# A change to a kernel

A Trainium2 kernel in raw Bass. Each change is traced through the code before it is run; then its result is given, and at the end why.

## The inputs

From the reference program:

~~~python
D_MODEL = 1024
BATCH = 1
SEQ = 1024
DEPTH = 1
GRID_W = 64
CTX_LEN = 256
EPS = 1e-6
CONV_CH = 256
CONV_WIDTH = 31
GDN_HEADS = 4
GDN_DK = 64
GDN_DV = 64
GDN_WIDTH = GDN_HEADS * GDN_DV
GDN_QKV = 2 * GDN_HEADS * GDN_DK + GDN_WIDTH
SHORT_CONV = 5
GDN_CHUNK = 64
HEAD_DIM = 64
ATTN_Q_HEADS = 8
ATTN_KV_HEADS = 2
ATTN_GROUP = ATTN_Q_HEADS // ATTN_KV_HEADS
ATTN_WIDTH = ATTN_Q_HEADS * HEAD_DIM
Q_BLOCK = 128
ROPE_THETA = 10000.0
MIX_WIDTH = CONV_CH + GDN_WIDTH + ATTN_WIDTH
N_GROUPS = 4
EXPERTS_PER_GROUP = 8
N_EXPERTS = N_GROUPS * EXPERTS_PER_GROUP
TOP_K = 2
D_EXPERT = 512
MOE_BLOCK = 128
IN_SIZES = (GDN_QKV, 2 * GDN_HEADS, 2 * GDN_HEADS,
            ATTN_KV_HEADS * HEAD_DIM, ATTN_KV_HEADS * HEAD_DIM,
            CONV_CH, CONV_CH, GDN_WIDTH, ATTN_WIDTH)
CTX_STATE_COLS = GDN_QKV + 4 * GDN_HEADS + 2 * ATTN_KV_HEADS * HEAD_DIM
D_IN = CTX_STATE_COLS + 2 * CONV_CH + GDN_WIDTH + ATTN_WIDTH
kernel_name = "hybrid_conv_deltanet_gqa_hmoe_dit"
~~~

The reference program's inputs, by name, type and shape:

~~~text
x: float32 [1, 1024, 1024]
c: float32 [1, 1024]
ctx: float32 [1, 256, 1024]
c_ctx: float32 [1024]
mod_w: float32 [1, 1024, 6144]
mod_b: float32 [1, 6144]
norm1_g: float32 [1, 1024]
norm2_g: float32 [1, 1024]
w_in: float32 [1, 1024, 2320]
conv_dw_w: float32 [1, 31, 256]
conv_dw_b: float32 [1, 256]
conv_ln_g: float32 [1, 256]
conv_ln_b: float32 [1, 256]
conv_pw_w: float32 [1, 256, 256]
conv_pw_b: float32 [1, 256]
gdn_conv_w: float32 [1, 5, 768]
gdn_a_log: float32 [1, 2, 4]
gdn_dt_bias: float32 [1, 2, 4]
gdn_norm_g: float32 [1, 64]
attn_q_norm_g: float32 [1, 64]
attn_k_norm_g: float32 [1, 64]
w_out: float32 [1, 1024, 1024]
router_group_w: float32 [1, 1024, 4]
router_group_b: float32 [1, 4]
router_expert_w: float32 [1, 1024, 32]
router_expert_b: float32 [1, 32]
expert_w_gate: float32 [1, 32, 1024, 512]
expert_w_up: float32 [1, 32, 1024, 512]
expert_w_down: float32 [1, 32, 512, 1024]
final_norm_g: float32 [1024]
~~~

## The kernel

This version passes the check below. Parts that the changes do not touch are left out, as marked.

~~~python
from contextlib import ExitStack
import concourse.bass as bass
from concourse import mybir
F32 = mybir.dt.float32
F32R = mybir.dt.float32r
I32 = mybir.dt.int32
U32 = mybir.dt.uint32
ALU = mybir.AluOpType
ACT = mybir.ActivationFunctionType
AX = mybir.AxisListType
P = 128
D = 1024
KT = D // P
L, LC = 1024, 256
NT, NCT = L // P, LC // P
TA = NT + NCT
TOK = L + LC
# ... lines 18 to 21 left out
NE, NG, EPG, FE = 32, 4, 8, 512
# ... lines 23 to 25 left out
def constants():
# ... lines 27 to 34 left out
    cst = np.concatenate([np.asarray(m, np.float32) for m in wide_masks + narrow], axis=1)
    row = np.repeat(np.arange(L // 64), 64).astype(np.float32)
    col = (np.arange(L) % 64).astype(np.float32)
    inv = (10000.0 ** (-np.arange(16, dtype=np.float32) / 16)).astype(np.float32)
    ang = np.stack([row[:, None] * inv, col[:, None] * inv], axis=1)
    cos = np.cos(ang).astype(np.float32)
    sin = np.sin(ang).astype(np.float32)
    ctab = np.stack([cos, cos], axis=2).reshape(L, 64)
    stab = np.stack([-sin, sin], axis=2).reshape(L, 64)
    rope = np.concatenate([ctab, stab], axis=1).astype(np.float32)
# ... lines 45 to 47 left out
def trunk(nc, x, c, ctx_in, c_ctx, mod_w, mod_b, norm1_g, norm2_g, w_in,
# ... lines 49 to 51 left out
          expert_w_gate, expert_w_up, expert_w_down, final_norm_g, cst, rope, out):
    ctx = ExitStack()
    with ctx:
        live = []
        def sem(name):
            live.append(nc.alloc_semaphore(name))
            return live[-1]
# ... lines 59 to 66 left out
        psum = ctx.enter_context(nc.psum_tensor("psum", [P, 8, 512], F32))
        def at(kb, *dims, dt=F32):
            n = 1
            for d in dims:
                n *= d
            o = int(kb * 256)
            v = arena[:, o:o + n] if o < CUT else small[:, o - CUT:o - CUT + n]
            if dt != F32:
                v = v.bitcast(dt)
            if len(dims) == 2:
                v = v.rearrange("p (a b) -> p a b", a=dims[0])
            elif len(dims) == 3:
                v = v.rearrange("p (a b c) -> p a b c", a=dims[0], b=dims[1])
            elif len(dims) == 4:
                v = v.rearrange("p (a b c d) -> p a b c d", a=dims[0], b=dims[1], c=dims[2])
            return v
# ... lines 83 to 94 left out
        def drow(v, n=P):
            return v.flatten().partition_broadcast(n)
# ... lines 97 to 103 left out
        cvg = at(186.25, 2, L + CW - 1)
# ... lines 105 to 115 left out
        epst = at(o + .5, 1)
        ropet, cacc, kn = at(149, NT, P), at(131, 2, L), at(51, TA, KVH, HD)
        ktmp, qtmp = at(56, TA, KVH, HD), [at(59, QH, HD), at(61, QH, HD)]
        sqc, lstd = at(141, 2, 2, 512), [at(141, 512), at(145, 512)]
        mean_w, ones = at(63, P), at(63.5, HD)
        ssh, rsh, eps_h = at(88.5, 96), at(89, 96), at(89.5, 2)
        wtap_r = at(186.25 + 15 / 256, 1024)
        sacc = at(201, 1284)
        dwT, gwT = at(206.125, 2, CW), at(206.375, 6, SW)
        ccol = at(206.5, 4, 2)
# ... lines 126 to 132 stand in the diff
        s_w12, s_w12b, s_wkv, s_w3, s_modb = sem("s_w12"), sem("s_w12b"), sem("s_wkv"), sem("s_w3"), sem("s_modb")
        s_ring = [sem(f"s_ring{i}") for i in range(3)]
        s_pads, s_cs = sem("s_pads"), sem("s_cs")
        s_slice, s_modrow, s_cols, s_colv = sem("s_slice"), sem("s_modrow"), sem("s_cols"), sem("s_colv")
        s_gates = sem("s_gates")
        s_ssq, s_std, s_rstd, s_xn = sem("s_ssq"), sem("s_std"), sem("s_rstd"), sem("s_xn")
        s_pj, s_pja, s_pjd = sem("s_pj"), sem("s_pja"), sem("s_pjd")
        s_tap, s_tapt, s_tapv, s_col, s_gain, s_rope = (sem("s_" + n) for n in ("tap", "tapt", "tapv", "col", "gain", "rope"))
        s_pad2, s_sc, s_silu, s_conv = (sem("s_" + n) for n in ("pad2", "sc", "silu", "conv"))
        s_kv, s_ssk, s_stdk, s_kn = (sem("s_" + n) for n in ("kv", "ssk", "stdk", "kn"))
        s_sqp, s_ssq2, s_std2, s_rec, s_vq, s_pq = (sem("s_" + n) for n in ("sqp", "ssq2", "std2", "rec", "vq", "pq"))
        s_ones, s_mean, s_xc, s_sqc, s_var, s_lstd, s_lrec, s_ln, s_hc = (
            sem("s_" + n) for n in ("ones", "mean", "xc", "sqc", "var", "lstd", "lrec", "ln", "hc"))
        qn = qtok.rearrange("p t (h d) -> p t h d", d=HD)
        idr = at_r("ident_r", 88, P)
        attnT, convT = at(17, 4, L), at(33, 2, L)
        zero_one = at(154.625, 2)
        kTh = at_r("kTh", 64, KVH, TOK)
        kTl = at_r("kTl", 74, KVH, TOK)
        pT = at(90, 8, 512)
        acc = at(106, 2, 2, 512)
        inv = at(14, 512)
        q_hl = [at_r(f"q_hl{i}", kb, 4, P) for i, kb in enumerate((84, 86, 57, 55))]
# ... lines 156 to 167 stand in the diff
        s2_pwm, s2_out, s2_ev = sem("s2_pwm"), sem("s2_out"), sem("s2_ev")
        SPLIT_DVE = 2
        JOBS, PAIRS = 2 * QH, QH
        KTL = TA
        KCH = [(0, 512), (512, 512), (1024, 256)]
        MISC = 3
        GROUPS = [(0, 2), (2, 4), (6, 4)]
# ... lines 175 to 200 left out
        def evac_jobs(eng, me, n0, n1):
            for n in range(n0, n1):
# ... lines 203 to 210 left out
                if kind == "xT":
                    a0, na = GROUPS[i]
                    w = 1 if i == 0 else 0
                    dst, src = hT[:, j, a0 * P:(a0 + na) * P], b[:, 0:na * P]
                    if e == "A":
                        nc.scalar.activation(dst, src, ACT.Identity, bias=colB1[:, j, w:w + 1],
                                             scale=colA1[:, j, w:w + 1]).then_inc(done, 1)
                    else:
                        nc.vector.tensor_scalar(dst, src, colA1[:, j, w:w + 1], colB1[:, j, w:w + 1],
# ... lines 220 to 231 left out
                if kind == "qkv":
                    t0, nt = CHUNKS[j]
                    o = 2 + t0 + (4 if j else 0)
                    dst, src = qkvT[:, i, o:o + nt], b[:, 0:nt]
                elif kind == "kv":
                    nc.scalar.activation(ab[:, i, :], b[:, 0:16], ACT.Copy)
                    dst, src = kvtok[:, i, :], b[:, 16:272]
# ... lines 239 to 241 left out
                elif kind == "q":
# ... lines 243 to 245 left out
                    dst, src = qtok[:, i, :], b
                if e == "A":
                    nc.scalar.activation(dst, src, ACT.Copy).then_inc(done, 1)
                else:
                    nc.vector.tensor_copy(dst, src).then_inc(done, 1)
# ... lines 251 to 270 left out
        def conformer_step():
# ... lines 272 to 277 left out
            if j == 0:
                nc.vector.wait_ge(s_pjd, evacuated(27 + 4 * m, "D"))
                ins = nc.vector.tensor_scalar(cacc[:, m, :], cvg[:, m, 0:L], dwT[:, m, 0:1], ccol[:, 0, m:m + 1],
                                              ALU.mult, ALU.add)
            else:
                ins = nc.vector.scalar_tensor_tensor(cacc[:, m, :], cvg[:, m, j:j + L], dwT[:, m, j:j + 1],
# ... lines 284 to 286 left out
        def split_queries(eng, e, n, hi, split, before_):
            hh, h = divmod(n, QH)
            src, dst = qn[:, hh * 4:hh * 4 + 4, h, :], q_hl[n % 4]
            if n >= 4:
                eng.wait_ge(s2_row, n - 3)
            e.tensor_copy(dst[:, :, 0:64], src).then_inc(hi, 1)
            eng.wait_ge(hi, before_ + 1)
            e.tensor_tensor(dst[:, :, 64:128], src, dst[:, :, 0:64], ALU.subtract).then_inc(split, 1)
# ... lines 295 to 307 left out
        def queries(act, n):
# ... lines 309 to 311 left out
            nc.scalar.activation(qT2[n % 4], psum[:, MISC, :], ACT.Copy).then_inc(s2_qt, 1)
# ... lines 313 to 337 left out
        def row_out(act, n):
# ... lines 339 to 341 left out
            nc.scalar.activation(qTm[n % 4], psum[:, MISC, :], ACT.Copy).then_inc(s2_rowv, 1)
# ... lines 343 to 395 left out
        def _(pool):
            nc.gpsimd.memset(eps_h[:, 0:1], EPS)
            nc.gpsimd.memset(eps_h[:, 1:2], 64 * EPS)
            nc.gpsimd.memset(epst, EPS).then_inc(s_pads, 1)
            pool.wait_ge(s_tapt, 1)
            for v in (cvg[:, :, 0:15], cvg[:, :, 15 + L:30 + L]):
# ... lines 402 to 437 left out
        def _(act):
# ... lines 439 to 441 left out
            for a in range(TA):
# ... lines 443 to 447 left out
                if a in (1, 5, 9):
# ... lines 449 to 451 left out
                    nc.scalar.activation(rstd[:, a0:a0 + na], ssq[:, a0:a0 + na], ACT.Sqrt, bias=epst,
# ... lines 453 to 467 left out
            nc.scalar.activation(idr, ident, ACT.Copy).then_inc(s2_idr, 1)
            act.wait_ge(s_ssk, 1)
            nc.scalar.activation(ssh[:, 64:84], ssh[:, 64:84], ACT.Sqrt, bias=eps_h[:, 0:1], scale=1.0 / HD).then_inc(s_stdk, 1)
            def keys_out(g0):
                for g in range(g0, g0 + 3):
# ... lines 473 to 475 left out
                    nc.scalar.activation(kTh[:, v, o:o + w], psum[:, g % 3, 0:w], ACT.Copy).then_inc(s2_ktv, 1)
            for t in range(NT):
# ... lines 478 to 480 left out
                nc.scalar.activation(v, v, ACT.Sqrt, bias=eps_h[:, 1:2], scale=1.0).then_inc(s_std2, 1)
                if t == 0:
                    for hh in range(2):
                        act.wait_ge(s_var, hh + 1)
                        nc.scalar.activation(lstd[hh], psum[:, 2 * hh, :], ACT.Sqrt, bias=eps_h[:, 0:1]).then_inc(s_lstd, 1)
# ... lines 486 to 488 left out
            for m in range(2):
                nc.scalar.activation(cacc[:, m], cacc[:, m], ACT.Silu,
                                     bias=ccol[:, 2, m:m + 1], scale=ccol[:, 1, m:m + 1]).then_inc(s_hc, 1)
# ... lines 492 to 774 left out
        front.close()
        middle = ExitStack()
        b2 = middle.enter_context(nc.Block())
        def heads_of(p):
            return 2 * p, 2 * p + 1
        def order2(p, j, b):
            return 2 * KTL * p + 4 * (j // 2) + 2 * b + j % 2
# ... lines 782 to 795 stand in the diff
                        k = 2 * (KTL - 3) * p + 2 * (j - 3) + b
                        pool.wait_ge(s2_exp, order2(p, j, b) + 1)
                        if j == 3:
                            pool.wait_ge(s2_first, 2 * p + b + 1)
                        else:
                            pool.wait_ge(s2_add, k - 1)
                        nc.gpsimd.tensor_tensor(acc[:, p % 2, b], acc[:, p % 2, b], pT[:, order2(p, j, b) % 8], ALU.add
# ... lines 803 to 848 left out
        def _(act):
# ... lines 850 to 860 left out
            def raw_out(p):
                hh, m = divmod(p, QH // 2)
                act.wait_ge(s2_pv, KTL * (p + 1))
                nc.scalar.activation(attnT[:, m, hh * 512:(hh + 1) * 512], psum[:, 7, :], ACT.Copy).then_inc(s2_ev, 1)
            for p in range(PAIRS):
                more = p + 1 < PAIRS
                for jj in range(KTL // 2):
# ... lines 868 to 880 left out
                    if p < 4 and jj == 4:
                        m, hh = p % 2, p // 2
                        act.wait_ge(s2_pwm, p + 1)
                        nc.scalar.activation(convT[:, m, hh * 512:(hh + 1) * 512], psum[:, MISC, :], ACT.Identity,
                                             bias=ccol[:, 3, m:m + 1]).then_inc(s2_out, 1)
# ... lines 886 to 889 left out
        def _(pe):
# ... lines 891 to 932 left out
            pe.wait_ge(s2_pw, 16)
# ... lines 934 to 1013 left out
        gdnT = at(57, 2, L)
        low_h = nc.dram_tensor("low_blocks", (TA, P, 512), F32)
        inv_h = nc.dram_tensor("inverse_blocks", (2, 8, TA, 8 * 256), F32)
# ... lines 1017 to 1022 left out
        early_dram = nc.dram_tensor("early_out", (L, 512), F32).ap()
        third = ExitStack()
        b3 = third.enter_context(nc.Block())
        def sems(names):
            return (sem("s3_" + n) for n in names.split())
# ... lines 1028 to 1033 left out
        s3_dlow, s3_dinc, s3_G, s3_Q, s3_L, s3_PT = sems("dlow dinc G Q L PT")
        s3_low = [sem("s3_low0"), sem("s3_low1")]
        s3_sys, s3_base, s3_back, s3_inv = ([sem(f"s3_{n}{g}") for g in range(2)] for n in ("sys", "base", "back", "inv"))
# ... lines 1037 to 1039 left out
        s3_est = [sem("s3_est0"), sem("s3_est1")]
# ... lines 1041 to 1065 left out
        def inverse_in(eng, g, n):
            s0, ns = SLOTS[g]
            v = (XT_all, X_all)[n]
            for m in range(8):
                rows = bass.AP(inv_h, ((n * 8 + m) * TA + 2 * s0) * 8 * 256, [[16, 16], [256, 16 * ns], [1, 16]])
# ... lines 1071 to 1074 left out
        def _(sp):
# ... lines 1076 to 1081 left out
            def collect(t):
                g = group(t)
                sp.wait_ge(s3_low[t % 2], 16 * (t // 2 + 1))
                for n in range(8):
                    q0 = t % 2 * 64 + n * 8
                    diagonal = bass.AP(low_h, t * P * 512 + n * 16 * 512 + n % 4 * 16, [[64, 8], [512, 16], [1, 16]])
# ... lines 1088 to 1194 left out
        def _(act):
            link = [0]
            def chain(ins):
                link[0] += 1
                bump(act, s3_a, ins, link[0])
            def tokens(t):
                act.wait_ge(s3_tr, 2 * t + 1)
                nc.scalar.activation(tok[:, t, 0:2].rearrange("p a h d -> p (a h d)"), psum[:, 2 * t % 4, :], ACT.Copy
# ... lines 1203 to 1213 left out
            nc.scalar.activation(gy, gy, ACT.Ln, bias=1.0).then_inc(s3_abs, 1)
# ... lines 1215 to 1218 left out
            nc.scalar.activation(v[:, :, 0], v[:, :, 0], ACT.Sqrt, bias=e2[:, 1:2], scale=float(HD))
            nc.scalar.activation(v[:, :, 1], v[:, :, 1], ACT.Sqrt, bias=e2[:, 0:1], scale=1.0).then_inc(s3_stdn, 1)
            def transposed(t):
# ... lines 1222 to 1227 left out
                nc.scalar.activation(kqT[:, t % 2, 0:na], psum[:, 0, 0:na * P].rearrange("p (a n) -> p a n", a=na), ACT.Copy)
                nc.scalar.activation(kbT[:, t % 2], psum[:, 1, :].rearrange("p (a n) -> p a n", a=4), ACT.Copy
# ... lines 1230 to 1246 left out
            for t in range(1, TA):
                transposed(t)
                decayed(t)
                if t <= 5:
                    zeros = ident[:, 0:HD].unsqueeze(1).unsqueeze(1).broadcast_to([P, 2, 8, HD])
                    nc.scalar.activation(XT_all[:, 2 * t - 2:2 * t], zeros, ACT.Copy, scale=0.0).then_inc(s3_clear, 1)
# ... lines 1253 to 1257 left out
            def early_sums(t):
# ... lines 1259 to 1261 left out
                nc.scalar.activation(early_y[t % 2], psum[:, EARLY_BANK[t], :], ACT.Copy).then_inc(s3_ey, 1)
# ... lines 1263 to 1276 left out
            def merged(t, level):
                act.wait_ge(s3_WT, 2 * t + 1 + level)
                for c_ in range(2):
                    last = nc.scalar.activation(WT_[half(c_), t % 2], bank(4 * (t % 2) + c_)[half(c_)], ACT.Copy)
                last.then_inc(s3_WTv, 1)
            def corner(t):
                act.wait_ge(s3_R32, t + 1)
                for c_ in range(2):
                    r = slice(64 * c_ + 32, 64 * c_ + 64)
                    last = nc.scalar.activation(X_all[r, t, 4:8, 0:32], bank(4 * (t % 2) + 2 + c_)[r, 4:8, 0:32], ACT.Copy)
                last.then_inc(s3_T1, 1)
            def outputs(t):
# ... lines 1289 to 1292 left out
                for c_ in range(2):
                    last = nc.scalar.activation(wT_all[:, t, :, half(c_)], bank(b0 + c_)[:, 0:4], ACT.Copy)
                last.then_inc(s3_wv, 1)
                if lat(t):
                    act.wait_ge(s3_u, t + 1)
                    for i in range(2):
                        last = nc.scalar.activation(qgT_all[:, t - NCT, 2 * i:2 * i + 2],
                                                    psum[:, b0 + i, 256:512].rearrange("p (h n) -> p h n", h=2), ACT.Copy)
# ... lines 1301 to 1309 left out
        def _(dve):
            link = [0]
            def chain(ins):
                link[0] += 1
                bump(dve, s3_v, ins, link[0])
# ... lines 1315 to 1381 left out
            def base(g, steps):
# ... lines 1383 to 1401 left out
            for t in range(TA):
# ... lines 1403 to 1413 left out
                if t == LAST_TILE[0]:
                    base(0, range(1, 16))
# ... lines 1416 to 1440 left out
            for t in range(TA):
# ... lines 1442 to 1445 left out
                if t < 5:
                    base(1, range(1 + 3 * t, 4 + 3 * t))
        @b3.tensor
        def _(pe):
# ... lines 1450 to 1544 left out
            def blocks(b, t, lhs, rhs, which=range(8)):
                for a in which:
# ... lines 1547 to 1567 left out
            def second(t):
# ... lines 1569 to 1612 left out
            second(0)
            for t in range(TA):
# ... lines 1615 to 1618 left out
                if t + 1 < TA:
                    second(t + 1)
# ... lines 1621 to 1638 left out
        def sems4(names):
            return (sem("s4_" + n) for n in names.split())
# ... lines 1641 to 1683 left out
        def _(act):
            for i in range(4, STEPS):
                for d in range(2):
# ... lines 1687 to 1692 left out
                    nc.scalar.activation(o1s[r, i % 2].rearrange("p h n -> p (h n)"), psum[r, 4 + d, 0:256], ACT.Copy
                                         ).then_inc(s4_o1c, 1)
            act.wait_ge(s4_oss, 1)
            nc.scalar.activation(oss, oss, ACT.Sqrt, bias=epst, scale=1.0 / HD).then_inc(s4_std, 1)
            for n in range(4):
                m, hh = divmod(n, 2)
                act.wait_ge(s4_yt, n + 1)
                nc.scalar.activation(gdnT[:, m, hh * 512:(hh + 1) * 512], psum[:, n, :], ACT.Copy).then_inc(s4_yv, 1)
            for t in range(NT):
# ... lines 1702 to 1707 left out
                nc.scalar.activation(rstd[:, t:t + 1], ssq[:, t:t + 1], ACT.Sqrt, bias=epst, scale=1.0 / D
# ... lines 1709 to 1712 left out
            def chain(ins):
                link[0] += 1
                bump(dve, s4_v, ins, link[0])
# ... lines 1716 to 1849 left out
            for n in range(2 * NT):
                if n >= 4:
                    pe.wait_ge(s4_ev, n - 3)
                    pe.wait_ge(s4_early, 16)
                    sums(n)
                project(n, late_k).then_inc(s4_mm, 1)
        fourth.close()
# ... lines 1857 to 1862 stand in the diff
            return (0, P, "rank", r),
        def three_and_one(r):
            return (0, 96, "rank", r), (96, 32, "rank", 20 + r)
        def halves(r):
            return (0, 64, "rank", r), (64, 64, "rank", r + 1)
        quarters = tuple((32 * i, 32, "rank", 22 + i) for i in range(4))
        STEPS6 = [three_and_one(6), full(1), halves(12), three_and_one(7), halves(14), full(2), three_and_one(8), spill(0),
                  quarters, full(0), full(0), halves(16), three_and_one(9), halves(18), full(3), full(4),
                  three_and_one(10), halves(20), three_and_one(11), full(5)]
        NS = len(STEPS6)
        SHARED = {s for s in range(1, NS) if STEPS6[s] == STEPS6[s - 1]}
# ... lines 1874 to 1877 left out
        def first_row(s):
            _, width, kind, r = STEPS6[s][0]
            if kind == "spill":
                return LOOP_ROW + r * P
            if r == 0:
                return P if s in SHARED else 0
            return (r + 1) * P if r < 12 else (13 + (r - 12) // 2) * P if r < 22 else 18 * P
# ... lines 1885 to 1894 left out
        sel1, sel2, selS = at(169, NT, NE), at(170, NT, NE), at(171, NT, NE)
        before = at(172, NE, NT + 1)
# ... lines 1897 to 1900 left out
        rk, cap, base, diff, lim = (at(178 + .125 * i, NE) for i in range(5))
        gt, gt2, onehot = (at(179 + .125 * i, NE) for i in range(3))
        keyc, rkc, exf = at(179.5, 1), at(179.53125, 1), at(179.625, NE + 1)
        ended = at(180, NE, NE)
        blkf = at(184, NE)
        slf1, slf2 = at(184.75, NT), at(184.875, NT)
        e_row, g_row, j_row, b_row = at(186, NE), at(186.25, NE), at(186.5, 8), at(186.75, NE)
        rev_row, rev_col, e_col = at(187, NE), at(187.25, 1), at(187.3125, 1)
        rbias = at(188, NG + NE)
# ... lines 1910 to 1916 stand in the diff
        table, loop_rows, loop_mark = at(193, NB, dt=I32), at(193.5, 1, dt=I32), at(193.75, NE + 3)
        loop_zero = at(193.53125, 1, dt=I32)
        loop_y = at(193.5625, NE + 1, dt=I32)
        row_hot, blk, above = at(32, 2, NT, P), at(41, 2, NT, 2, NB), at(60.75, 2, NT, NB + 1)
# ... lines 1921 to 1928 stand in the diff
            return (sem("s5_" + n) for n in names.split())
        s5_wr, s5_early, s5_iota, s5_rows, s5_ex, s5_loop = sems5("wr early iota rows ex loop")
        s5_v, s5_t, s5_ta, s5_td = sems5("v t ta td")
        s5_lt, s5_lta, s5_ltd, s5_l, s5_le, s5_exp, s5_e2 = sems5("lt lta ltd l le exp e2")
        s5_sel, s5_rank, s5_slot, s5_ord = sems5("sel rank slot ord")
        s5_gt, s5_rk, s5_hot, s5_exf = sems5("gt rk hot exf")
        s5_xn, s5_lane, s5_tab, s5_table = sems5("xn lane tab table")
        FT = FE // P
        RING_KB = (16, 97, 113, 129, 145, 0, 32, 48, 161)
        NR = len(RING_KB)
# ... lines 1939 to 1945 stand in the diff
        done6 = {"G": s6_G, "U": s6_U, "D": s6_D}
        from6 = {"G": gw, "U": uw, "D": dw}
        order6 = []
        for s in range(NS):
            for kind, u in (("G", s), ("U", s), ("D", s - 1)):
                if u >= 0 and u not in SHARED:
                    order6 += [(kind, u, h) for h in range(WIDTH[u])]
# ... lines 1953 to 1955 left out
        LOOP_SLOT = {"G": place6["G", NS - 1, 0], "U": place6["U", NS - 1, 0], "D": place6["D", NS - 2, 0]}
        LOOP_SLOT = {kind: (slot, max(n for s_, n, _ in place6.values() if s_ == slot))
                     for kind, (slot, _, _) in LOOP_SLOT.items()}
        LAST_SLOT = len(order6) % NR, len(order6) // NR + 1, order6[-NR]
        assert LAST_SLOT[0] not in [slot for slot, _ in LOOP_SLOT.values()]
        def expert_in(sp, kind, s, h):
            slot, n, before_ = place6[kind, s, h]
            _, _, group, r = STEPS6[s][h]
            if group == "spill":
                ex = sp.value_load(spill_e[0:1, r:r + 1], min_val=0, max_val=NE - 1)
            else:
                ex = sp.value_load(exs[0:1, r:r + 1], min_val=0, max_val=NE - 1)
            if before_:
                sp.wait_ge(done6[before_[0]], last_use(before_[1]) + 1)
            sp.dma_start(ring6[slot], from6[kind][:, bass.ds(ex, 1)].rearrange("p e f -> p (e f)")).then_inc(s6_w[slot], 16)
        EARLY6 = 5
        @b5.sync
        def _(sp):
# ... lines 1974 to 1978 left out
            for t in range(NT):
                sp.dma_start(xn_dram[t * P:(t + 1) * P, :], xn[t]).then_inc(s5_xn, 16)
# ... lines 1981 to 1985 left out
        def _(pool):
# ... lines 1987 to 1992 left out
            e.memset(loop_zero, 0)
            e.memset(gpad, NEG)
            f = dict(allow_small_or_imprecise_dtypes=True)
            e.iota(e_row, [[1, NE]], base=0, channel_multiplier=0, **f)
            e.iota(g_row, [[1, NG], [0, EPG]], base=0, channel_multiplier=0, **f)
            e.iota(j_row, [[P, 8]], base=0, channel_multiplier=0, **f)
            e.iota(b_row, [[1, NE]], base=0, channel_multiplier=0, **f)
            e.iota(rev_row, [[-1, NE]], base=NE - 1, channel_multiplier=0, **f)
# ... lines 2001 to 2007 stand in the diff
            e.iota(loop_y[:, 0:1], [[0, 1]], base=first_row(NS - 1) // P, channel_multiplier=0, **f).then_inc(s5_iota, 1)
        @b5.scalar
        def _(act):
            for n in range(2 * KT):
                hh, k = divmod(n, KT)
                if k % 2 == 0:
                    act.wait_ge(s5_t, n + 1)
                    nc.scalar.activation(h2T[:, hh, k], psum[:, n % 4, :], ACT.Identity, bias=colB2[:, k:k + 1],
                                         scale=colA2[:, k:k + 1]).then_inc(s5_ta, 1)
            act.wait_ge(s5_lt, 1)
            nc.scalar.activation(lgT[0:NG + NE, 0], psum[0:NG + NE, 4, :], ACT.Copy).then_inc(s5_lta, 1)
            act.wait_ge(s5_le, 1)
            nc.scalar.activation(gexp, gexp, ACT.Exp).then_inc(s5_exp, 1)
# ... lines 2021 to 2027 stand in the diff
            nc.scalar.activation(loop_w[:, 0:1], psum[:, 4, b:b + 1], ACT.Copy).then_inc(s5_table, 1)
        @b5.vector
        def _(dve):
            e = nc.vector
            link = [0]
            def chain(ins):
                link[0] += 1
                bump(dve, s5_v, ins, link[0])
# ... lines 2036 to 2067 left out
            for m, i, f_, sel in ((m1, i1, i1f, sel1), (m2, i2, i2f, sel2)):
# ... lines 2069 to 2075 left out
                chain(e.tensor_tensor(sel, erow, f_.broadcast_to([P, NT, NE]), ALU.is_equal))
                if sel is sel1:
                    chain(e.scalar_tensor_tensor(le, sel, NEG, le, ALU.mult, ALU.add))
            m1v, m2v = m1[:, :, 0], m2[:, :, 0]
            e.tensor_tensor(e2, m2v, m1v, ALU.subtract).then_inc(s5_le, 1)
            chain(e.tensor_tensor(selS, sel1, sel2, ALU.add))
# ... lines 2082 to 2093 left out
            e.scalar_tensor_tensor(key, psum[:, 7, 256:256 + NE], float(NE), rev_row, ALU.mult, ALU.add)
            chain(e.scalar_tensor_tensor(keyc[0:NE], psum[0:NE, 7, 288:289], float(NE), rev_col[0:NE], ALU.mult, ALU.add))
# ... lines 2096 to 2103 left out
            e.tensor_scalar(base, rank, 12.0, float(P), ALU.min, ALU.mult)
            for v, (lo, hi) in zip(steps, ((0, 1), (12, 22), (22, 26), (26, NE))):
                e.tensor_scalar(v, rank, float(lo), float(hi), ALU.max, ALU.min)
            chain(e.tensor_scalar(steps[4], rank, 26.0, -1440.0, ALU.is_ge, ALU.mult))
            for v, size, below in zip(steps, (128.0, 64.0, 32.0, 128.0), (6, 12, 22, None)):
                if below:
                    e.scalar_tensor_tensor(cap, rank, float(below), cap, ALU.is_lt, ALU.add)
                else:
                    e.tensor_scalar(cap, cap, 32.0, 32.0, ALU.mult, ALU.add)
                chain(e.scalar_tensor_tensor(base, v, size, base, ALU.mult, ALU.add))
            chain(e.scalar_tensor_tensor(base, steps[4], -float(12 * 64 + 22 * 32 + 26 * P), base, ALU.add, ALU.add))
# ... lines 2115 to 2121 left out
            chain(e.tensor_tensor_scan(bend, nbs, zer, 0.0, ALU.add, ALU.add))
            chain(e.tensor_tensor(bst, bend, nbs, ALU.subtract))
            chain(e.scalar_tensor_tensor(diff, bst, float(P), cap, ALU.mult, ALU.subtract))
            chain(e.scalar_tensor_tensor(diff, diff, float(LOOP_ROW), base, ALU.add, ALU.subtract))
            def wide(row):
                return row.unsqueeze(1).broadcast_to([P, NT, NE])
            ranks = psum[:, 7, 0:NT * NE].rearrange("p (t n) -> p t n", t=NT)
            chain(e.tensor_tensor(late, ranks, wide(cap), ALU.is_ge))
# ... lines 2130 to 2139 stand in the diff
                chain(e.tensor_tensor(above[:, n], at_slot.broadcast_to([P, NT, NB + 1]),
                                      blk_edge.unsqueeze(1).broadcast_to([P, NT, NB + 1]), ALU.is_ge))
                e.tensor_tensor(blk_w[:, n], above[:, n, :, 0:NB], above[:, n, :, 1:NB + 1], ALU.subtract)
# ... lines 2143 to 2149 stand in the diff
            dve.wait_ge(s5_lane, 2)
            chain(e.tensor_tensor(ended[0:1], bend[0:1].unsqueeze(1).broadcast_to([1, NE, NE]),
                                  b_row[0:1].unsqueeze(2).broadcast_to([1, NE, NE]), ALU.is_le))
            chain(e.tensor_reduce(blkf[0:1], ended[0:1], AX.X, ALU.add))
            chain(e.tensor_scalar(blkf[0:1], blkf[0:1], float(NE - 1), None, ALU.min))
            e.tensor_copy(spill_e[0:1], blkf[0:1, 0:SPILL])
            e.tensor_copy(loop_e[0:1, 1:1 + NE - SPILL], blkf[0:1, SPILL:])
# ... lines 2157 to 2162 stand in the diff
                hh, k = divmod(n, KT)
                if n >= 4:
                    if n % 2 == 0:
                        pe.wait_ge(s5_ta, n // 2 - 1)
                    else:
                        pe.wait_ge(s5_td, n // 2 - 1)
                for t in range(4):
# ... lines 2170 to 2200 left out
            for n in range(2):
                pe.wait_ge(s5_lane, n + 1)
                for t in range(NT):
                    last = nc.tensor.matmul(psum[:, 4, 0:2 * NB], row_hot[:, n, t], blk[:, n, t].rearrange("p a b -> p (a b)"),
# ... lines 2205 to 2207 left out
        xg = at(177, D)
        xT = at(181, KT, P)
        hid, hT = at(185, FE), at(189, FT, P)
        ye = at(194.5, D)
        gate2 = at(187, 512), at(191, 512)
        sixth = ExitStack()
        b6 = sixth.enter_context(nc.Block())
# ... lines 2215 to 2226 stand in the diff
        def trips(eng):
            return eng.value_load(loop_n[0:1, 0:1], min_val=1, max_val=NE)
        def row_block(rows, b):
            if isinstance(b, int):
                return rows[b * P:(b + 1) * P, :]
            return rows.rearrange("(b p) n -> b p n", p=P)[bass.ds(b, 1)].rearrange("b p n -> (b p) n")
        def rows_of(s):
            return first_row(s) // P if isinstance(s, int) and s < NS else s + (LOOP_ROW // P + SPILL - NS)
        @b6.sync
        def _(sp):
            sp.wait_ge(s5_loop, 1)
            for s in range(NS):
# ... lines 2239 to 2244 left out
            def loop_in(kind, i, at_):
                slot = LOOP_SLOT[kind][0]
                ex = sp.value_load(loop_e[0:1, bass.ds(at_, 1)], min_val=0, max_val=NE - 1)
                sp.wait_ge(done6[kind], i + (NS if kind != "D" else NS - 1))
                sp.dma_start(ring6[slot], from6[kind][:, bass.ds(ex, 1)].rearrange("p e f -> p (e f)")
                             ).then_inc(s6_w[slot], 16)
            with sp.Fori(0, n) as i:
                loop_in("G", i, i + 1)
                loop_in("U", i, i + 1)
                loop_in("D", i, i)
            ex = sp.value_load(loop_e[0:1, bass.ds(n, 1)], min_val=0, max_val=NE - 1)
# ... lines 2256 to 2263 stand in the diff
            sp.wait_ge(s7_st, 16 * NT)
        @b6.gpsimd
        def _(pool):
            def rows_in(s):
                b = rows_of(s)
                if isinstance(b, int):
                    which = table[:, b:b + 1]
                else:
                    which = loop_rows
                    col = table[:, bass.ds(b, 1)]
# ... lines 2274 to 2301 stand in the diff
            def tokens(s):
                act.wait_ge(s6_X, s + 1)
                for k in range(4):
                    last = nc.scalar.activation(xT[:, k], psum[:, 2, k * P:(k + 1) * P], ACT.Identity,
                                                bias=colB2[:, k:k + 1], scale=colA2[:, k:k + 1])
                last.then_inc(s6_xA, 1)
            def gate(s):
                act.wait_ge(s6_G, s + 1)
                nc.scalar.activation(hid, psum[:, 0, :], ACT.Silu).then_inc(s6_sg, 1)
# ... lines 2311 to 2328 stand in the diff
            tokens(0)
            for s in range(NS):
                step(s)
# ... lines 2332 to 2338 stand in the diff
                    act.wait_ge(s7_ssq, t)
                nc.scalar.activation(sq7, x1[:, t], ACT.Square, accum_out=ssq[:, t:t + 1]).then_inc(s7_ssq, 1)
                act.wait_ge(s7_ssq, t + 1)
                nc.scalar.activation(rstd[:, t:t + 1], ssq[:, t:t + 1], ACT.Sqrt, bias=epst, scale=1.0 / D).then_inc(s7_std, 1)
        @b6.vector
        def _(dve):
            dve.wait_ge(s5_table, 2)
# ... lines 2346 to 2356 left out
            def result(s, stored):
                dve.wait_ge(s6_D, s + 1)
                if stored is not None:
                    dve.wait_ge(s6_yst, stored)
                if isinstance(s, int):
                    w = wtab[:, first_row(s) // P:first_row(s) // P + 1]
                else:
                    w = loop_w[:, bass.ds(s - (NS - 1), 1)]
                for hh in range(2):
                    last = nc.vector.scalar_tensor_tensor(ye[:, 512 * hh:512 * hh + 512], psum[:, 4 + hh, :], w, gate2[hh],
                                                          ALU.mult, ALU.mult)
                last.then_inc(s6_yD, 1)
            def step(s):
                hidden(s)
                tokens(s + 1)
                if not isinstance(s, int) or s:
                    result(s - 1, None if isinstance(s, int) and s == 1 else (s - 1) * 16)
            tokens(0)
            for s in range(NS):
                step(s)
            n = trips(dve)
            with dve.Fori(0, n) as i:
                step(i + NS)
            result(n + (NS - 1), (n + (NS - 1)) * 16)
            def rows_added(t):
                if t in POOL_SUMS:
# ... lines 2383 to 2389 stand in the diff
            for t in range(NT + 1):
                if t < NT:
                    rows_added(t)
                if t:
                    u = t - 1
                    if u == 0:
                        dve.wait_ge(s7_row, 16)
                    dve.wait_ge(s7_std, u + 1)
                    nc.vector.reciprocal(rstd[:, u:u + 1], rstd[:, u:u + 1]).then_inc(s7_rstd, 1)
                    dve.wait_ge(s7_rstd, u + 1)
                    nc.vector.scalar_tensor_tensor(yo[:, u], x1[:, u], rstd[:, u:u + 1], gainF, ALU.mult, ALU.mult
                                                   ).then_inc(s7_out, 1)
        @b6.tensor
        def _(pe):
            def tokens(s):
                pe.wait_ge(s6_xg, (s + 1) * 16)
                for k in range(KT):
                    last = nc.tensor.transpose(psum[:, 2 + k // 4, (k % 4) * P:(k % 4 + 1) * P], xg[:, k::KT], ident)
# ... lines 2408 to 2417 left out
            def landed(kind, s):
                ws = []
                if isinstance(s, int) and s < NS:
                    for h, (first, width, _, _) in enumerate(STEPS6[s]):
                        slot, n, _ = place6[kind, owner(s), h]
                        pe.wait_ge(s6_w[slot], 16 * n)
                        ws.append((first, width, ring6[slot]))
                else:
                    slot, n = LOOP_SLOT[kind]
                    pe.wait_ge(s6_w[slot], (s + (n + 1 - (NS if kind != "D" else NS - 1))) * 16)
                    ws.append((0, P, ring6[slot]))
                return ws
            def gate(s):
                pe.wait_ge(s6_xA, s + 1)
                pe.wait_ge(s6_xD, s + 1)
                if not isinstance(s, int) or s:
                    pe.wait_ge(s6_sg, s)
                product(0, xT, landed("G", s), KT, slice(0, FE)).then_inc(s6_G, 1)
            def up(s):
                if not isinstance(s, int) or s:
                    pe.wait_ge(s6_h, s)
                product(1, xT, landed("U", s), KT, slice(0, FE)).then_inc(s6_U, 1)
            def down(s, ws=None):
                pe.wait_ge(s6_hT, s + 1)
                if not isinstance(s, int) or s:
                    pe.wait_ge(s6_yD, s)
# ... lines 2444 to 2446 left out
                last.then_inc(s6_D, 1)
            def hidden(s):
                pe.wait_ge(s6_h, s + 1)
                if not isinstance(s, int) or s:
# ... lines 2451 to 2462 left out
            for s in range(NS):
                step(s, s - 1 if s else None)
            n = trips(pe)
            with pe.Fori(0, n) as i:
                step(i + NS, i + (NS - 1))
            slot, count, _ = LAST_SLOT
            pe.wait_ge(s6_w[slot], 16 * count)
            down(n + (NS - 1), [(0, P, ring6[slot])])
        sixth.close()
_INS = ["x", "c", "ctx", "c_ctx", "mod_w", "mod_b", "norm1_g", "norm2_g", "w_in",
# ... lines 2473 to 2475 left out
        "expert_w_gate", "expert_w_up", "expert_w_down", "final_norm_g"]
def kernel(**inputs):
# ... lines 2478 to 2484 left out
    for name, a in named:
        arrays[f"in_{name}"] = a
        args.append(nc.dram_tensor(f"in_{name}", a.shape, mybir.dt.from_np(a.dtype), kind="ExternalInput").ap())
    out = nc.dram_tensor("out", (1, L, D), F32, kind="ExternalOutput").ap()
# ... lines 2489 to 2491 left out
~~~

## The check

Each version is built for the chip and then run in the instruction-level simulator with its race detector on. The run must end, and the outputs must be finite and agree with the reference within bounds. A version can fail by a data race, a semaphore race, a deadlock, NaN or inf, wrong values, a read of memory that it has not written, or a refusal by the build. The simulator fills memory that was never written with NaN and refuses most reads of bytes that still belong to an earlier tile.

## Change 1, to the kernel above

~~~diff
--- before.py
+++ after.py
@@ -126,7 +126,7 @@
         qgr, kgr = at(206.53125, HD), at(206.78125, HD)
         NX = 19 + NE + 5
         xn_dram = nc.dram_tensor("normed_rows", (L, D), F32).ap()
-        y_dram = nc.dram_tensor("expert_out", (NX * P, D), F32).ap()
+        y_dram = nc.dram_tensor("expert_out", (2 * L, D), F32).ap()
         gate_dram = nc.dram_tensor("gate_rows", (2, D), F32).ap()
         s_small, s_id = sem("s_small"), sem("s_id")
         s_x = [sem(f"s_x{i}") for i in range(TA)]
@@ -156,12 +156,11 @@
         qT2 = [at_r(f"qT2_{i}", kb, 512) for i, kb in enumerate((51, 139, 0, 4))]
         qTm = [at_r(f"qTm_{i}", kb, 512) for i, kb in enumerate((53, 202.5, 2, 6))]
         wpw = at(61, 2, 256)
-        zrow = at(201, 256)
         s2_kt, s2_ktv, s2_ktl, s2_zo, s2_zk, s2_zero, s2_idr = (
             sem("s2_" + n) for n in ("kt", "ktv", "ktl", "zo", "zk", "zero", "idr"))
         s2_t, s2_qt, s2_a, s2_nm, s2_row, s2_rowv = (sem("s2_" + n) for n in ("t", "qt", "a", "nm", "row", "rowv"))
         s2_hi, s2_qs, s2_hi2, s2_qs2 = sem("s2_hi"), sem("s2_qs"), sem("s2_hi2"), sem("s2_qs2")
-        s2_zrow, s2_fill, s2_pw = sem("s2_zrow"), sem("s2_fill"), sem("s2_pw")
+        s2_pw = sem("s2_pw")
         s2_st, s2_exp, s2_pv, s2_first, s2_add, s2_den, s2_rec, s2_o = (
             sem("s2_" + n) for n in ("st", "exp", "pv", "first", "add", "den", "rec", "o"))
         s2_part = sem("s2_part")
@@ -782,14 +781,9 @@
         @b2.sync
         def _(sp):
             sp.dma_start(wpw, conv_pw_w.rearrange("a (k p) n -> p (a k) n", p=P)).then_inc(s2_pw, 16)
-            sp.wait_ge(s2_zrow, 1)
-            sp.dma_start(y_dram.rearrange("(p b) (a n) -> p (b a) n", p=P, n=256),
-                         zrow.unsqueeze(1).broadcast_to([P, NX * D // 256, 256])).then_inc(s2_fill, 16)
             sp.wait_ge(s2_pw, 16)
-            sp.wait_ge(s2_fill, 16)
         @b2.gpsimd
         def _(pool):
-            nc.gpsimd.memset(zrow, 0.0).then_inc(s2_zrow, 1)
             for p in range(PAIRS):
                 for j in range(3, KTL):
                     for b in range(2):
@@ -1857,6 +1851,7 @@
         retire_semaphores()
         CAPS = [256] + [128] * 5 + [96] * 6 + [64] * 10 + [32] * 10
         SPILL = 1
+        NO_ROW = 4 * L
         def spill(j):
             return (0, P, "spill", j),
         def full(r):
@@ -1910,7 +1905,7 @@
         early, ones5 = at(190, P), at(190.5, P)
         i1f, i2f, e2, wsum = at(191.5, NT, 1), at(191.625, NT, 1), at(191.75, NT), at(191.875, NT)
         w1, w2 = at(202.5, NT), at(202.625, NT)
-        slot1, slot2 = at(202.75, NT, dt=I32), at(202.875, NT, dt=I32)
+        out_rows = at(202.75, NX, dt=I32)
         exs, loop_e, loop_n = at(203, NE, dt=I32), at(203.25, NE + 1, dt=I32), at(203.5, 1, dt=I32)
         spill_e = at(203.53125, SPILL, dt=I32)
         NB = NX
@@ -1921,8 +1916,10 @@
         blk_id, blk_w = blk[:, :, :, 0], blk[:, :, :, 1]
         NL = NB - LOOP_ROW // P - SPILL
         wtab, loop_w = at(198.5, NB), at(198.75, NL + 1)
-        blk_edge, lane_row, tok_col = at(184.25, NB + 1), at(181, P), at(185, NT, 1)
+        blk_edge, lane_row, out_col = at(184.25, NB + 1), at(181, P), at(185.5, 2, NT)
         blk_no, lane = at(185.125, 2, NT), at(185.25, 2, NT)
+        second = at(181, NB)
+        loop_out, out_mark = at(194.1875, 1, dt=I32), at(194.25, NE + 3)
         fifth = ExitStack()
         b5 = fifth.enter_context(nc.Block())
         def sems5(names):
@@ -1939,7 +1936,7 @@
         ring6 = [at(kb, 4096) for kb in RING_KB]
         s6_w = [sem(f"s6_w{i}") for i in range(NR)]
         s6_G, s6_U, s6_D = sem("s6_G"), sem("s6_U"), sem("s6_D")
-        s6_xg, s6_col = sem("s6_xg"), sem("s6_col")
+        s6_xg, s6_col, s6_xz, s6_out, s5_xrows = sem("s6_xg"), sem("s6_col"), sem("s6_xz"), sem("s6_out"), sem("s5_xrows")
         gw = expert_w_gate.rearrange("a e (p k) f -> p (a e) (k f)", p=P)
         uw = expert_w_up.rearrange("a e (p k) f -> p (a e) (k f)", p=P)
         dw = expert_w_down.rearrange("a e (p k) f -> p (a e) (k f)", p=P)
@@ -2001,7 +1998,7 @@
             e.iota(rev_col, [[0, 1]], base=NE - 1, channel_multiplier=-1, **f)
             e.iota(blk_edge, [[P, NB + 1]], base=0, channel_multiplier=0, **f)
             e.iota(lane_row, [[1, P]], base=0, channel_multiplier=0, **f)
-            e.iota(tok_col, [[P, NT]], base=0, channel_multiplier=1, **f)
+            e.iota(out_col, [[L, 2], [P, NT]], base=-NO_ROW, channel_multiplier=1, **f)
             e.iota(e_col, [[0, 1]], base=0, channel_multiplier=1, **f).then_inc(s5_iota, 1)
             e.iota(loop_y, [[1, NE + 1]], base=LOOP_ROW // P + SPILL - 1, channel_multiplier=0, **f).then_inc(s5_iota, 1)
             pool.wait_ge(s5_iota, 2)
@@ -2021,7 +2018,7 @@
             act.wait_ge(s5_le, 2)
             nc.scalar.activation(e2, e2, ACT.Exp).then_inc(s5_e2, 1)
             act.wait_ge(s5_tab, 1)
-            nc.scalar.activation(table, psum[:, 4, 0:NB], ACT.Copy).then_inc(s5_table, 1)
+            nc.scalar.activation(out_rows, psum[:, 4, 0:NB], ACT.Copy, bias=float(NO_ROW)).then_inc(s5_table, 1)
             nc.scalar.activation(wtab, psum[:, 4, NB:2 * NB], ACT.Copy)
             nc.scalar.activation(loop_w[:, 1:], psum[:, 4, 2 * NB - NL:2 * NB], ACT.Copy)
             b = NB + first_row(NS - 1) // P
@@ -2130,10 +2127,9 @@
             chain(e.tensor_tensor(late, late, wide(diff), ALU.mult))
             chain(e.tensor_tensor(pos, ranks, wide(base), ALU.add))
             chain(e.tensor_tensor(pos, pos, late, ALU.add))
-            for sel, sf, slot in ((sel1, slf1, slot1), (sel2, slf2, slot2)):
+            for sel, sf in ((sel1, slf1), (sel2, slf2)):
                 chain(e.tensor_tensor(sel, sel, pos, ALU.mult))
                 chain(e.tensor_reduce(sf, sel, AX.X, ALU.add))
-                e.tensor_copy(slot, sf).then_inc(s5_slot, 1)
             dve.wait_ge(s5_xn, 16 * NT)
             for n, (sf, w) in enumerate(((slf1, w1), (slf2, w2))):
                 at_slot = sf.unsqueeze(2)
@@ -2143,7 +2139,7 @@
                 chain(e.tensor_reduce(blk_no[:, n], above[:, n], AX.X, ALU.add))
                 chain(e.tensor_scalar(blk_no[:, n], blk_no[:, n], -float(P), float(P), ALU.mult, ALU.add))
                 chain(e.tensor_tensor(lane[:, n], sf, blk_no[:, n], ALU.add))
-                e.tensor_tensor(blk_id[:, n], blk_w[:, n], tok_col.broadcast_to([P, NT, NB]), ALU.mult)
+                e.tensor_tensor(blk_id[:, n], blk_w[:, n], out_col[:, n].unsqueeze(2).broadcast_to([P, NT, NB]), ALU.mult)
                 chain(e.tensor_tensor(blk_w[:, n], blk_w[:, n], w.unsqueeze(2).broadcast_to([P, NT, NB]), ALU.mult))
                 e.tensor_tensor(row_hot[:, n], lane[:, n].unsqueeze(2).broadcast_to([P, NT, P]),
                                 lane_row.unsqueeze(1).broadcast_to([P, NT, P]), ALU.is_equal).then_inc(s5_lane, 1)
@@ -2157,6 +2153,9 @@
             r = STEPS6[NS - 1][0][3]
             e.tensor_copy(loop_e[0:1, 0:1], exf[0:1, r:r + 1])
             e.tensor_scalar(loop_n[0:1], bend[0:1, NE - 1:NE], -float(SPILL), 1.0, ALU.add, ALU.max).then_inc(s5_loop, 1)
+            dve.wait_ge(s5_table, 1)
+            chain(e.tensor_scalar(second, out_rows, float(L), -float(L), ALU.is_ge, ALU.mult))
+            e.tensor_tensor(table, out_rows, second, ALU.add).then_inc(s5_xrows, 1)
         @b5.tensor
         def _(pe):
             for n in range(2 * KT):
@@ -2215,12 +2214,13 @@
         def sems6(names):
             return (sem("s6_" + n) for n in names.split())
         s6_X, s6_xA, s6_xD, s6_sg, s6_h, s6_H, s6_hT, s6_yD, s6_yst, s6_g2 = sems6("X xA xD sg h H hT yD yst g2")
-        y1, y2 = at(0, NT, D), at(32, NT, D)
+        y12 = at(0, 2, NT, D)
+        y1, y2 = y12[:, 0], y12[:, 1]
         gainF = at(101, D)
         sq7 = at(113, D)
         yo = at(117, NT, D)
-        POOL_SUMS = (5, 6, 7)
-        rows_mark, stores_mark = at(194, 1), at(194.125, 1)
+        POOL_SUMS = (1, 3, 5, 7)
+        rows_mark = at(194, 1)
         s7_y = [sem(f"s7_y{t}") for t in range(NT)]
         s7_row, s7_sum, s7_pair, s7_x2, s7_ssq, s7_std, s7_rstd, s7_out, s7_st = (
             sem("s7_" + n) for n in "row sum pair x2 ssq std rstd out st".split())
@@ -2256,8 +2256,12 @@
             slot, _, before_ = LAST_SLOT
             sp.wait_ge(done6[before_[0]], last_use(before_[1]) + 1)
             sp.dma_start(ring6[slot], dw[:, bass.ds(ex, 1)].rearrange("p e f -> p (e f)")).then_inc(s6_w[slot], 16)
-            sp.wait_ge(s6_D, n + NS)
-            sp.dma_start(gainF, final_norm_g.partition_broadcast(P)).then_inc(s7_row, 16)
+            pairs = y_dram.rearrange("(m t p) n -> t p m n", m=2, p=P)
+            sp.wait_ge(s6_yst, (n + NS) * 16)
+            for t in range(NT):
+                sp.dma_start(y12[:, :, t], pairs[t]).then_inc(s7_y[t], 16)
+                if t == 1:
+                    sp.dma_start(gainF, final_norm_g.partition_broadcast(P)).then_inc(s7_row, 16)
             for t in range(NT):
                 sp.wait_ge(s7_out, t + 1)
                 sp.dma_start(out[0, t * P:(t + 1) * P, :], yo[:, t]).then_inc(s7_st, 16)
@@ -2274,28 +2278,40 @@
                     nc.gpsimd.tensor_tensor(loop_rows, col, loop_zero, ALU.add).then_inc(s6_col, 1)
                     pool.wait_ge(s6_col, s - NS)
                     nc.gpsimd.tensor_tensor(loop_mark[:, bass.ds(s - NS, 1)], epst, epst, ALU.add)
-                nc.gpsimd.indirect_dma_start(xg, None, xn_dram[:, :], bass.IndirectOffsetOnAxis(ap=which, axis=0)
-                                             ).then_inc(s6_xg, 16)
-            pool.wait_ge(s5_table, 1)
+                nc.gpsimd.indirect_dma_start(xg, None, xn_dram[:, :], bass.IndirectOffsetOnAxis(ap=which, axis=0),
+                                             bounds_check=L - 1, oob_is_err=False).then_inc(s6_xg, 16)
+            def rows_out(s):
+                pool.wait_ge(s6_yD, s + 1)
+                if isinstance(s, int):
+                    which = out_rows[:, first_row(s) // P:first_row(s) // P + 1]
+                else:
+                    which = loop_out
+                    b = pool.value_load(loop_y[0:1, bass.ds(s - (NS - 1), 1)], min_val=0, max_val=NX - 1)
+                    nc.gpsimd.tensor_tensor(loop_out, out_rows[:, bass.ds(b, 1)], loop_zero, ALU.add).then_inc(s6_out, 1)
+                    pool.wait_ge(s6_out, s - (NS - 2))
+                    nc.gpsimd.tensor_tensor(out_mark[:, bass.ds(s - (NS - 1), 1)], epst, epst, ALU.add)
+                nc.gpsimd.indirect_dma_start(y_dram[:, :], bass.IndirectOffsetOnAxis(ap=which, axis=0), ye, None,
+                                             bounds_check=2 * L - 1, oob_is_err=False).then_inc(s6_yst, 16)
+            nc.gpsimd.memset(xg, 0.0).then_inc(s6_xz, 1)
+            pool.wait_ge(s6_xz, 1)
+            pool.wait_ge(s5_xrows, 1)
             pool.wait_ge(s5_xn, 16 * NT)
             rows_in(0)
             for s in range(1, NS + 1):
                 pool.wait_ge(s6_X, s)
                 rows_in(s)
+                if s >= 2:
+                    rows_out(s - 2)
             n = trips(pool)
             with pool.Fori(0, n) as i:
                 pool.wait_ge(s6_X, i + (NS + 1))
                 rows_in(i + (NS + 1))
+                rows_out(i + (NS - 1))
             pool.wait_ge(s6_xg, (n + (NS + 1)) * 16)
             nc.gpsimd.tensor_tensor(rows_mark, epst, epst, ALU.add)
-            pool.wait_ge(s6_yst, (n + NS) * 16)
-            nc.gpsimd.tensor_tensor(stores_mark, epst, epst, ALU.add)
-            for t in range(NT):
-                for dst, slot in ((y1, slot1), (y2, slot2)):
-                    nc.gpsimd.indirect_dma_start(dst[:, t], None, y_dram[:, :],
-                                                 bass.IndirectOffsetOnAxis(ap=slot[:, t:t + 1], axis=0)).then_inc(s7_y[t], 16)
+            rows_out(n + (NS - 1))
             for i, t in enumerate(POOL_SUMS):
-                pool.wait_ge(s7_y[t], 32)
+                pool.wait_ge(s7_y[t], 16)
                 nc.gpsimd.tensor_tensor(y1[:, t], y1[:, t], y2[:, t], ALU.add).then_inc(s7_pair, 1)
         @b6.scalar
         def _(act):
@@ -2311,18 +2327,9 @@
             def hidden(s):
                 act.wait_ge(s6_H, s + 1)
                 nc.scalar.activation(hT, psum[:, 6, :].rearrange("p (k n) -> p k n", k=FT), ACT.Copy).then_inc(s6_hT, 1)
-            def result(s):
-                act.wait_ge(s6_yD, s + 1)
-                if isinstance(s, int):
-                    b = first_row(s) // P
-                else:
-                    b = act.value_load(loop_y[0:1, bass.ds(s - (NS - 1), 1)], min_val=0, max_val=NX - 1)
-                act.dma_start(row_block(y_dram, b), ye).then_inc(s6_yst, 16)
             def step(s):
                 gate(s)
                 tokens(s + 1)
-                if not isinstance(s, int) or s:
-                    result(s - 1)
                 hidden(s)
             for hh in range(2):
                 act.dma_start(gate2[hh], drow(gate_dram[1:2, 512 * hh:512 * hh + 512])).then_inc(s6_g2, 16)
@@ -2332,7 +2339,6 @@
             n = trips(act)
             with act.Fori(0, n) as i:
                 step(i + NS)
-            result(n + (NS - 1))
             for t in range(NT):
                 act.wait_ge(s7_x2, t + 1)
                 if t:
@@ -2383,7 +2389,7 @@
                     dve.wait_ge(s7_pair, POOL_SUMS.index(t) + 1)
                     nc.vector.tensor_tensor(x1[:, t], x1[:, t], y1[:, t], ALU.add).then_inc(s7_x2, 1)
                     return
-                dve.wait_ge(s7_y[t], 32)
+                dve.wait_ge(s7_y[t], 16)
                 nc.vector.tensor_tensor(x1[:, t], x1[:, t], y1[:, t], ALU.add).then_inc(s7_sum, 1)
                 dve.wait_ge(s7_sum, t + 1)
                 nc.vector.tensor_tensor(x1[:, t], x1[:, t], y2[:, t], ALU.add).then_inc(s7_x2, 1)
~~~

### Trace

1. The diff, hunk by hunk.
 - `y_dram`: `NX * P` rows to `2 * L`.
 - `zrow`, `s2_zrow`, `s2_fill`, the zero memset and the fill DMA are removed from the second block.
 - `NO_ROW = 4 * L` is added.
 - `slot1`/`slot2` go; `out_rows` at 202.75 has NX int32 columns.
 - `tok_col` becomes `out_col` at 185.5; new are `second` (181), `loop_out` (194.1875) and `out_mark` (194.25).
 - New semaphores: `s6_xz`, `s6_out`, `s5_xrows`.
 - The iota fills `out_col` from base -4096; ACT writes `out_rows` with bias 4096; DVE builds `blk_id` from `out_col` and `table` from `out_rows`.
 - `y12` spans 0 to 64 KiB; `POOL_SUMS` goes from (5, 6, 7) to (1, 3, 5, 7); `stores_mark` is dropped.
 - SP loads `y12` and `gainF` after `s6_yst`.
 - Pool clears `xg`, gathers with bounds and scatters `ye` by `rows_out`; ACT loses `result`.
 - DVE waits `s7_y[t]` at 16 instead of 32.

2. Sizes. NX = 19 + 32 + 5 = 56, so `out_rows` takes 224 bytes, 202.75 to 202.96875, below `exs` at 203. `out_col` takes 64 bytes from 185.5, past `lane`, which ends at 185.3125. `loop_out` is 4 bytes; `out_mark` is 35 columns, 140 bytes, ending at about 194.387, below `ye` at 194.5. `second` ends at 181.21875 over `lane_row`. Is `lane_row` still needed then? DVE writes `second` after `s5_table` reaches 1; ACT raises that after `s5_tab`, which comes from the PE product that waits `s5_lane` for both n. The last read of `lane_row` is the instruction that raises `s5_lane`, so the overlap is ordered.

3. Index values. `out_col` is token + 1024 n - 4096, so -4096 to -2049. A filled (block, lane) sums to that value and an empty one to 0. With the bias, filled gives 0 to 2047 and empty gives 4096. `second` is -1024 where `out_rows` is at least 1024, so `table` is a token 0 to 1023, or 3072 when empty. These integers are exact in fp32. The gather bound L-1 skips 3072, the scatter bound 2L-1 skips 4096. A skipped `xg` lane holds zero from the memset or an older row; both are finite. Each (token, choice) owns one row of `y_dram`, so no index repeats among the stored ones, which meets the Trainium skill's DMA-page demand for unique scatter indices, and the 2048 rows are all covered without the old zero fill.

4. Waits for new reads. Pool reads `table` after `s5_xrows`, and `out_rows` is covered by it, because DVE had waited `s5_table`. The `xg` memset covers 177 to 181, where `exf` and `ended` lived. DVE waits on `second` through `chain` after reading those in order, before its last instruction of the fifth block, so only the block boundary is left to order Pool after it. The boundary's code is not printed.

5. Pool main loop against DVE. s = 1: waits `s6_X` 1, `rows_in(1)`. s = 2: `rows_in(2)`, then `rows_out(0)` waits `s6_yD` 1. DVE gives it in `step(1)` after `tokens(1 + 1)`, which needs gather 2, already issued. A middle trip s: `rows_out(s - 2)` needs `result(s - 2)` in `step(s - 1)`, behind `tokens(s)`, whose gather was issued just before. That result waits `s6_yst` at (s - 2) * 16, met by scatters 0 to s - 3. In the dynamic loop i = 0 issues `rows_in(NS + 1)` and `rows_out(NS - 1)`; the tail is `rows_out(n + NS - 1)`. Scatters number n + NS, matching SP's `(n + NS) * 16`. No cycle appears.

6. Can `loop_out` be rewritten while a scatter still reads it? `rows_out(s)` first waits `s6_yD` s + 1; DVE reached that after waiting `s6_yst` s * 16, so scatter s - 1 has finished. `s6_out` is 1 on the first trip (wait NS-1-(NS-2) = 1) and n + 1 at the tail. `out_mark` index reaches n, at most 32, inside 35. `loop_y` has 33 entries, index at most 32. Its largest block is 19 + 32 = 51, under 56. Counts and bounds agree.

7. Final loads. `pairs` is (m t p) with m = 2, t = 8, giving [P, 2, D] per t, which matches `y12[:, :, t]`. The destination overlays ring slots at 0, 16, 32 and 48. SP waits for the last scatter, which follows the last `down`, so weight reads are over. Each `s7_y[t]` now gets one DMA of 16, and both Pool and DVE wait 16. `gainF` at 101 is loaded after the same wait.

8. The sums with the new `POOL_SUMS`. Pool raises `s7_pair` four times, for t = 1, 3, 5, 7; DVE waits index + 1, that is 1, 2, 3, 4. Does the other branch count correctly? It reads:
 `nc.vector.tensor_tensor(x1[:, t], x1[:, t], y1[:, t], ALU.add).then_inc(s7_sum, 1)` and then `dve.wait_ge(s7_sum, t + 1)`.
 The Pool branch only does `.then_inc(s7_x2, 1)` and returns. With (5, 6, 7), the DVE tiles were 0 to 4 in a row, so `s7_sum` equalled t + 1 each time. Now:
 - t = 0: `s7_sum` becomes 1, wait 1 passes.
 - t = 1: in `POOL_SUMS`; `s7_sum` stays 1.
 - t = 2: `s7_sum` becomes 2, wait asks for 3.
 No other printed line increments `s7_sum`: Pool's tail raises `s7_pair`, ACT's raises `s7_ssq` and `s7_std`, SP's raises `s7_y`, `s7_row` and `s7_st`. The whole of `rows_added` is printed. DVE is itself the only source and is blocked before its next increment.

9. Consequence. DVE never issues `s7_x2` number 3. In its loop at t = 2 `rows_added` comes before the output for u = 1, so `s7_out` stays at 1. ACT waits `s7_x2` 3, SP waits `s7_out` 2, and neither can free DVE.

10. Other places. `s5_slot` loses both increments; no printed line waits on it. ACT's step order without `result` keeps gate, tokens, hidden, and `s6_yD` is now waited on by Pool. The float bias on `ACT.Copy` with an int32 result is an immediate, which ScalarE takes; the Trainium skill does not say anything against it.

11. Weighing. The routing, scatter and reload appear consistent on the printed lines. The wait `s7_sum >= 3` at t = 2, with only two increments ever possible, holds on every schedule. The forecast is a hang in the final summation, after the expert steps complete.

Verdict before the run: it deadlocks (chance of passing: 3 in 100).

### Result

The version deadlocked.

~~~text
DeadlockException: Deadlock detected!
simulate(): machine quiescent with 17 timeline(s) still parked — deadlock:
  core 0 I-11375: parked on SemWait { wait: SyncWait { sync_type: semaphore, id: 171, ant_name: Some("s7_out"), wait_mode: sem_ge_imm, wait_value: Some(2), wait_reg: None }, receive_overhead_ns: 0 }
  core 0 I-11909: parked on SemWait { wait: SyncWait { sync_type: semaphore, id: 167, ant_name: Some("s7_x2"), wait_mode: sem_ge_imm, wait_value: Some(3), wait_reg: None }, receive_overhead_ns: 4 }
  core 0 I-12256: parked on SemWait { wait: SyncWait { sync_type: semaphore, id: 165, ant_name: Some("s7_sum"), wait_mode: sem_ge_imm, wait_value: Some(3), wait_reg: None }, receive_overhead_ns: 7 }
[cut]
~~~

## Trying a fix

Step 8 found this fault. The message's `s7_sum` wait for 3 is DVE's at t = 2, `s7_x2` 3 is ACT's and `s7_out` 2 is SP's. The repair must count only tiles outside `POOL_SUMS`, because only those increment `s7_sum`; no other printed wait counts it.

~~~diff
--- before.py
+++ after.py
@@ -2392,5 +2392,5 @@
                 dve.wait_ge(s7_y[t], 16)
                 nc.vector.tensor_tensor(x1[:, t], x1[:, t], y1[:, t], ALU.add).then_inc(s7_sum, 1)
-                dve.wait_ge(s7_sum, t + 1)
+                dve.wait_ge(s7_sum, len([u for u in range(t + 1) if u not in POOL_SUMS]))
                 nc.vector.tensor_tensor(x1[:, t], x1[:, t], y2[:, t], ALU.add).then_inc(s7_x2, 1)
             for t in range(NT + 1):
~~~

The waits at t = 0, 2, 4 and 6 become 1, 2, 3 and 4, each met by the increment just before it and still ordering the two additions into `x1[:, t]`. `s7_x2` then rises once per tile, and `s7_out` follows. The patch adds no storage or instruction. The hang shows that the run reached the final sums, but wrong values from the new routing or a race in the last stores could still show. Chance of passing: 88 in 100.

The patched version passed the check.

The run confirms that the counted wait ends the hang and that the rest of the change passes with it; the patched version was not run on a chip. The patch cures the fault: each wait still covers the `y1` addition just before `x1[:, t]` is read again. It adds no order beyond that, gives up no part of the change, and no other printed place needs the same mend.

## Why change 1 failed

The rule comes from the code: a wait must not ask for more increments than can reach it. In the passing kernel `POOL_SUMS = (5, 6, 7)` made the Vector tiles 0 to 4, a prefix of the loop, so the count equalled `t + 1` at each of them. The Trainium skill's page on debugging hangs lists unsatisfiable semaphore waits as a cause, so a chip would hang too (not run).

The trace in hindsight. The forecast was right. Steps 8 and 9 decided it, and both hold. Step 6's "largest block is 19 + 32 = 51" rests on `LOOP_ROW`, whose definition is left out, and step 4 left the ordering at the block boundary to unprinted code. The patched version keeps the new scatter, bounds, overlays and `s7_y` waits unchanged, so the check accepts them together; the run tested none of them alone and settles nothing about them on a chip.

To carry over. When work on loop tiles moves between engines, recount every wait written as a function of the loop index: `t + 1` fits a semaphore raised on only some tiles only while those tiles are a prefix of the loop.
